# A change to a kernel

A Trainium2 kernel in raw Bass. Each change is traced through the code before it is run; then its result is given, and at the end why.

## The inputs

From the reference program:

~~~python
D_MODEL = 1024
BATCH = 1
SEQ = 512
DEPTH = 2
N_MIXERS = 2
N_GLA_LAYERS = (DEPTH + 1) // 2
N_SWA_LAYERS = DEPTH // 2
GLA_HEADS = 4
GLA_DK = D_MODEL // 2
GLA_DV = D_MODEL
GLA_HK = GLA_DK // GLA_HEADS
GLA_HV = GLA_DV // GLA_HEADS
GLA_GATE_RANK = 16
GLA_GATE_NORMALIZER = 16.0
GLA_CHUNK = 64
GLA_IN = 2 * GLA_DK + 2 * GLA_DV + GLA_GATE_RANK
SWA_HEAD_DIM = 64
SWA_Q_HEADS = D_MODEL // SWA_HEAD_DIM
SWA_GROUP = 8
SWA_KV_HEADS = SWA_Q_HEADS // SWA_GROUP
SWA_WINDOW = 128
SWA_BLOCK = SWA_WINDOW
SWA_IN = (SWA_Q_HEADS + 2 * SWA_KV_HEADS) * SWA_HEAD_DIM
D_FF = 4 * D_MODEL
NORM_EPS = 1e-6
POOL_WINDOWS = (2, 4, 8, 16)
POOL_GROUP = D_MODEL // 8
POOL_WIDTH = POOL_GROUP * len(POOL_WINDOWS)
SSM_D_INNER = D_MODEL
SSM_HEAD_DIM = 64
SSM_HEADS = SSM_D_INNER // SSM_HEAD_DIM
SSM_GROUPS = 2
SSM_STATE = 128
SSM_CONV = 4
SSM_CHUNK = 128
SSM_CONV_DIM = SSM_D_INNER + 2 * SSM_GROUPS * SSM_STATE
EVEN_IN = POOL_WIDTH + SSM_D_INNER + SSM_CONV_DIM + SSM_HEADS
def setup_inputs(seed=0):
    out = dict(first_inputs(seed))
    for name, value in second_inputs(seed + 1).items():
        if name != "x":
            out[name + "_2"] = value
    return out
def setup_inputs(seed=0):
    import zlib
    import numpy as np
    out = dict(_drawn_inputs(seed))
    spreads = {}
    factors = {'gla_b_gate_up': 8.0,
     'swa_sinks': 7.274,
     'pool_scale_2': 3.714,
     'conv_b_2': 8.0,
     'd_skip_2': 8.0,
     'ssm_norm_w_2': 4.522,
     'q_norm_w_2': 8.0,
     'kv_norm_w_2': 5.023,
     'fgate_b_2': 29.944}
    for name, (base, spread) in spreads.items():
        noise = np.random.default_rng([zlib.crc32(name.encode()), seed]).standard_normal(out[name].shape)
        drawn = base * np.exp(spread * noise) if base else spread * noise
        out[name] = __import__('jax').numpy.asarray(drawn.astype(out[name].dtype))
    for name, factor in factors.items():
        out[name] = (out[name] * factor).astype(out[name].dtype)
    return out
~~~

## The kernel

This version passes the check below. Parts that the changes do not touch are left out, as marked.

~~~python
import itertools
from contextlib import ExitStack
from dataclasses import dataclass
import numpy as np
import concourse.bass as bass
from concourse import mybir
F32 = mybir.dt.float32
F32R = mybir.dt.float32r
U32 = mybir.dt.uint32
BF16 = mybir.dt.bfloat16
ALU = mybir.AluOpType
ACT = mybir.ActivationFunctionType
AX = mybir.AxisListType.X
P = 128
T = 512
NT = 4
D = 1024
NEG = -1.0e30
ALPHA = 4.0 ** 0.25
NS = 6
HEAD = 6
TAIL = 6
RW = 512
ROOM = 72704
C_ID, C_PW, C_TRIB, C_TRI, C_ONE, C_NEGM, C_SWA = 0, 128, 144, 272, 400, 528, 656
NCONST = 912
V_MIXPRE, V_MLPPRE, V_BQ, V_BK, V_PSC, V_CW, V_CB, V_SN, V_QN, V_KN = 0, 16, 32, 40, 42, 46, 94, 106, 114, 118
# ... lines 28 to 61 left out
        self.sem, self.n, self.at = sem, 0, {}
    def tick(self, *key, by=1):
        self.n += by
        if key:
            self.at[key] = self.n
        return by
# ... lines 68 to 72 left out
    def wait_ge(self, sig, *key):
        value = sig.n if not key else sig.at[key] if self.counted else sig.at.get(key, 0)
        if self.passed.get(sig, 0) < value:
            self.passed[sig] = value
            self.e.wait_ge(sig.sem, value)
# ... lines 78 to 83 left out
def program(nc, d, out):
    with ExitStack() as ctx:
# ... lines 86 to 101 left out
        WH = sb("WH", [P, NS, RW], F32R)
        WL = sb("WL", [P, NS, RW], F32R)
        WS = sb("WS", [P, NS, RW])
        CK = sb("CK", [P, NCONST])
        VC = sb("VC", [P, NV])
        ROWS = sb("ROWS", [P, NR_])
        ST = sb("ST", [P, 256])
        JUNK = sb("JUNK", [P, D])
        SM = sb("SM", [P, 3, 4, 8])
        NSINK = sb("NSINK", [P, 16])
        MB = sb("MB", [P, 7 * P], BF16)
        PAIR = sb("PAIR", [96, 16], F32R)
# ... lines 114 to 118 left out
        Y = sb("Y", [P, NT, D])
# ... lines 120 to 122 left out
        PS = [ctx.enter_context(nc.psum_tensor(f"PS{i}", [P, 512], F32)) for i in range(8)]
        def region(prefix, off, limit):
            pos = [off]
            def take(name, shape, dt=F32):
                n = int(np.prod(shape[1:])) * 4
                t = at(prefix + name, pos[0], shape, dt)
                pos[0] += (n + 31) // 32 * 32
                assert pos[0] <= limit, (prefix, name, pos[0] - limit)
                return t
            return take
        IDENT = CK[:, C_ID:C_ID + P]
        TRIB = CK[:, C_TRIB:C_TRIB + P]
        TRI = CK[:, C_TRI:C_TRI + P]
        ONES = CK[:, C_ONE:C_ONE + P]
        NEGM = CK[:, C_NEGM:C_NEGM + P]
        SWAM = CK[:, C_SWA:C_SWA + 2 * P]
        take = region("h_", s_off, s_end)
        HH = take("HH", [P, 16, T], F32R)
# ... lines 141 to 157 stand in the diff
        sKL = take("KL", [P, 2, T], F32R)
        sV = take("V", [P, NT, P])
        sS = take("S", [P, 6, 512])
        sPT = take("PT", [P, 4, 512])
        take = region("e_", s_off, s_end)
# ... lines 163 to 167 left out
        ePH = take("PH", [P, 4, T], F32R)
        ePL = take("PL", [P, 4, T], F32R)
# ... lines 170 to 176 stand in the diff
        eDF = take("DF", [P, 2, T])
        eACC1 = TB[:, :, :].rearrange("p a (b n) -> p (a b) n", b=2)
        eST = JUNK[:, :].rearrange("p (g n) -> p g n", g=2)
# ... lines 180 to 183 left out
        take = region("o_", s_off, s_end)
# ... lines 185 to 195 left out
        take = region("og_", gb_off, gb_end)
        oS = take("S", [P, 4, 512])
        oPT = take("PT", [P, 2, 512])
        mm = Sig(ctx.enter_context(nc.semaphore("matmul_done")))
        sc = Sig(ctx.enter_context(nc.semaphore("scalar_done")))
        ve = Sig(ctx.enter_context(nc.semaphore("vector_done")))
        po = Sig(ctx.enter_context(nc.semaphore("pool_done")))
        hi = Sig(ctx.enter_context(nc.semaphore("weight_hi_rounded")))
        lo = Sig(ctx.enter_context(nc.semaphore("weight_lo_rest")))
        landed = [Sig(ctx.enter_context(nc.semaphore(f"weight_landed{i}"))) for i in range(NS)]
        ld = {n: Sig(ctx.enter_context(nc.semaphore("ld_" + n))) for n in (
            "x0", "x1", "x2", "x3", "ident", "vecs", "const", "rows", "gate_up", "gains0", "gains1", "bands",
            "ln_mix0", "ln_ffn0", "rope", "key_rope", "ln_mix1", "ln_ffn1")}
        stored = Sig(ctx.enter_context(nc.semaphore("stored")))
        sigs = [mm, sc, ve, po, hi, lo, stored, *landed, *ld.values()]
# ... lines 211 to 216 stand in the diff
        def row(ap, n):
            return ap.rearrange("(o n) -> o n", o=1).broadcast_to((P, n))
# ... lines 219 to 230 left out
        def load(e, name, *pieces):
            for o, i in pieces:
                e.dma_start(o, i).then_inc(ld[name].sem, ld[name].tick(0, by=16))
        def weight_in(e, w, i):
            if i >= len(stream):
                return
            if i >= NS:
                w.wait_ge(lo, i - NS)
# ... lines 239 to 244 left out
        def weight_hi(e, w, i):
# ... lines 246 to 251 left out
            e.activation(WH[:, s, 0:n], WS[:, s, 0:n], ACT.Copy).then_inc(hi.sem, hi.tick(i))
        def weight_lo(e, w, i):
            if i >= len(stream):
# ... lines 255 to 270 stand in the diff
                if kind == "F":
                    return e.matmul(PS[b][0:mw, cs], weight[:, s, m * mw:(m + 1) * mw], x[:, cs], start=start, stop=stop,
                                    skip_group_check=head is not None)
                return e.matmul(PS[b][:, 0:n], x[:, m * P:(m + 1) * P], weight[:, s, 0:n], start=start, stop=stop,
                                skip_group_check=head is not None)
# ... lines 276 to 281 stand in the diff
                one(kc, m, WL, xh)
                return one(kc, m, WH, xl, stop=kc == nk - 1)
            def count(kc):
                n = width(i0 + kc)
                return (n + mw - 1) // mw if kind == "F" else NT
            k0 = 0
            if head is not None:
                k0 = HEAD
                for half in range(2):
# ... lines 291 to 294 left out
                    for kcs in (range(HEAD - 2), range(HEAD - 2, HEAD)):
                        for kc in kcs:
# ... lines 297 to 299 left out
                            for m in ms:
                                if kc == 0 and held.get(banks[m]):
                                    w.wait_ge(*held[banks[m]])
# ... lines 303 to 308 left out
                for kc in range(HEAD):
                    w.wait_ge(lo, i0 + kc)
# ... lines 311 to 315 left out
            for kc in range(k0, k1):
                w.wait_ge(lo, i0 + kc)
# ... lines 318 to 321 left out
                for m in range(n):
                    if kc == 0 and held.get(banks[m]):
                        w.wait_ge(*held[banks[m]])
                    q = three(kc, m)
                    if kc == nk - 1:
                        q.then_inc(mm.sem, mm.tick("done", name, m))
# ... lines 328 to 342 left out
                        q.then_inc(mm.sem, mm.tick("done", name, m))
# ... lines 344 to 347 left out
        def run(steps):
            for _ in steps:
                pass
# ... lines 351 to 361 left out
        def act_feat(e, w, name, half, banks, gain, free, js=range(4)):
            hs = slice(256 * half, 256 * half + 256)
            for j in js:
# ... lines 365 to 371 left out
                else:
                    w.wait_ge(ve, "vecs")
                    for c in range(2):
                        e.activation(AH[:, 2 * j + c, hs], p[:, 256 * c:256 * c + 256], ACT.Copy,
                                     scale=vcol(gain + 2 * j + c)).then_inc(sc.sem, sc.tick("feat", name, half, j))
        def dve_feat(e, w, name, half, banks, gain, free, js=range(4)):
# ... lines 378 to 394 left out
        def feats(name):
            return lambda kc, half, rest=True: [(ve, "feat", name, half, kc) if rest else (sc, "feat", name, half, kc // 2)]
# ... lines 397 to 410 left out
        def pe_rms_close(e, w, name, wsrc, nk, xs, ready, held, evict="sum", head=None):
# ... lines 412 to 464 left out
        def act_rms_close(e, w, name, nk, other, gain, normed, free, head=None):
# ... lines 466 to 491 left out
        def dve_rms_close(e, w, name, other, w_row, wtok, gain, normed, free, head=None):
# ... lines 493 to 574 left out
        def dve_ln_close(e, w, name, b0, b1, scale, g, b_, gtok, free, last=False):
# ... lines 576 to 594 left out
        def act_ln_close(e, w, name, nk, b1, free, last=False):
# ... lines 596 to 696 left out
        def pe_ffn(e, w, name, layer, o, ready, held, mid):
            wg, wu, wd = d["ffn_w_gate_2"][layer], d["ffn_w_up_2"][layer], d["ffn_w_down_2"][layer]
            sets = itertools.cycle(ffn_banks(o))
            for part, (g0, g1) in enumerate(FFN):
                for g in range(g0, g1):
                    b = next(sets)
                    def src(kc, g=g):
# ... lines 704 to 710 left out
                src = lambda cg: cols(wd[g0 * 256:g1 * 256, :], cg * 512, 512)
# ... lines 712 to 747 left out
        def dve_ffn(e, w, name, o, head, gtok, last):
            sets = itertools.cycle(ffn_banks(o))
            for part, (g0, g1) in enumerate(FFN):
                for g in range(g0, g1):
# ... lines 752 to 754 left out
                    for m in range(2):
# ... lines 756 to 764 left out
                        e.tensor_tensor(HL[:, j, :], HT[:, k, :], HH[:, j, :].bitcast(F32), ALU.subtract).then_inc(
# ... lines 766 to 773 left out
                for cg in range(2):
                    for t in range(NT):
                        x = X[:, t, cg * 512:(cg + 1) * 512]
                        w.wait_ge(mm, "done", f"{name}.dn{cg}", t)
                        e.scalar_tensor_tensor(x, x, ALPHA, PS[b[cg][t]][:, :], ALU.mult, ALU.add).then_inc(
# ... lines 779 to 789 left out
        gA, gB = BB, BA
        gC = gB[1:] + gB[:1]
        gD = [gB[1], gB[2], gB[0], gB[3]]
# ... lines 793 to 799 stand in the diff
            return (3 * h + k) % 4
        def g_slot_free(h, k):
            j = g_slot(h, k)
            for h0 in range(h - 1, -1, -1):
                for k0 in range(3):
                    if g_slot(h0, k0) == j:
                        return [(po, "qdec", h0), (ve, "kinv", h0), (ve, "kend", h0)][k0]
            return (ve, "vecs")
        def pe_gla(e, w, held):
            def first_half():
                pe_feat(e, w, "n0", y_tile, lambda t: (ve, "hn", "n0", t), 0, BA, held)
            def second_half():
                pe_feat(e, w, "n0", y_tile, lambda t: (ve, "hn", "n0", t), 1, BA, held)
            w.wait_ge(ld["vecs"], 0)
            w.wait_ge(ld["ident"], 0)
            e.transpose(PS[0][:, 0:NV], TB[0:NV, 0, 0:P], CK[0:NV, C_ID:C_ID + NV]).then_inc(mm.sem, mm.tick("vecs"))
            held[0] = (ve, "vecs")
            first_half()
            run(gemm(e, w, "gla.q", "F", cols(gw, 0, 512), 8, AHL, gA, feats("n0"), held, head=second_half))
            for h in range(4):
# ... lines 820 to 834 stand in the diff
                if kc in (2, 3):
                    gate_in(2 * kc - 4)
# ... lines 837 to 839 left out
            def decays(h):
# ... lines 841 to 843 left out
                w.wait_ge(ld["const"], 0)
# ... lines 845 to 847 left out
                held[b] = (ve, "tocome", h)
            for kc in gemm(e, w, "gla.v0", "T", cols(gw, 1024, 512), 8, AHL, gA, feats("n0"), held):
                if kc in DECAY_STEP:
                    decays(DECAY_STEP[kc])
            for t in range(NT):
                held[gA[t]] = (sc, "v", t, 0)
# ... lines 854 to 860 stand in the diff
                held[b] = (ve, "kendt", t)
            for kc in gemm(e, w, "gla.v1", "T", cols(gw, 1536, 512), 8, AHL, gB, feats("n0"), held):
                if kc in END_STEP:
                    end_keys(END_STEP[kc])
# ... lines 865 to 891 stand in the diff
                    b, oc = gOUT[h], slice((h % 2) * 256, (h % 2) * 256 + 256)
# ... lines 893 to 925 stand in the diff
                return (ve, "gated", t, 1)
            def second_gated():
# ... lines 928 to 930 left out
            pe_rms_close(e, w, "gla.out", lambda cg: cols(d["gla_w_out"][0], cg * 512, 512), 8, AHL, feats("gla.o"),
                         held, evict="put", head=second_gated)
            pe_feat(e, w, "gla.out", y_tile, lambda t: (ve, "hn", "gla.out", t), 0, BA, held)
        def act_gla(e, w):
            load(e, "ident", (CK[:, 0:C_PW + 16], d["k_const"][:, 0:C_PW + 16]))
# ... lines 936 to 942 stand in the diff
            for i in range(4):
                weight_hi(e, w, i)
            act_feat(e, w, "n0", 0, BA, V_MIXPRE, [], range(2))
            for t in range(2, 4):
                w.wait_ge(ld[f"x{t}"], 0)
                act_sumsq(e, w, "n0", t)
                weight_hi(e, w, t + 2)
            act_feat(e, w, "n0", 0, BA, V_MIXPRE, [], range(2, 4))
            act_feat(e, w, "n0", 1, BA, V_MIXPRE, [])
            run(weight_steps(weight_hi, e, w, "gla.q", 8))
            w.wait_ge(ld["const"], 0)
            e.activation(MB[:, 0:2 * P], SWAM, ACT.Copy).then_inc(sc.sem, sc.tick())
# ... lines 955 to 974 stand in the diff
            def decays(h):
                b, j = gB[h], [g_slot(h, k) for k in range(3)]
                w.wait_ge(mm, "cum", h)
                w.wait_ge(*g_slot_free(h, 0))
# ... lines 979 to 984 stand in the diff
                if kc in DECAY_STEP:
                    decays(DECAY_STEP[kc])
            def values(cg, banks):
                for t in range(NT):
                    w.wait_ge(mm, "done", f"gla.v{cg}", t)
                    e.activation(Y[:, t, cg * 512:(cg + 1) * 512], PS[banks[t]][:, :], ACT.Copy).then_inc(
# ... lines 991 to 998 stand in the diff
                for h in range(4):
                    w.wait_ge(sc)
                    e.activation(JUNK[:, 0:256], PS[gOUT[h]][:, (h % 2) * 256:(h % 2) * 256 + 256], ACT.Square,
                                 accum_out=ST[:, 80 + h:81 + h]).then_inc(sc.sem, sc.tick("gsq", t))
            def gate(t, cg):
                w.wait_ge(mm, "done", f"gla.g{cg}", t)
                e.activation(gG[:, t, cg * 512:(cg + 1) * 512], PS[gA[t]][:, :], ACT.Silu).then_inc(
# ... lines 1006 to 1019 left out
            act_rms_close(e, w, "gla.out", 8, None, V_MLPPRE, True, [(mm, "done", "gla.out.1", 3)],
                          head=lambda: act_feat(e, w, "gla.o", 1, gD, None, []))
        def dve_gla(e, w):
# ... lines 1023 to 1032 left out
            dve_feat(e, w, "n0", 1, BA, V_MIXPRE, [])
            e.tensor_tensor(PAIR[:, :], CK[0:96, C_ID:C_ID + 16], CK[0:96, C_ID + 32:C_ID + 48], ALU.add).then_inc(
                ve.sem, ve.tick("pair"))
            w.wait_ge(ld["rows"], 0)
            e.tensor_scalar(NSINK[:, :], ROWS[:, R_SINK:R_SINK + 16], -1.0, None, ALU.mult).then_inc(
# ... lines 1038 to 1054 stand in the diff
                w.wait_ge(sc, "inv", h)
                e.tensor_copy(gBL[:, 0, h, :], b3[:, :, 63]).then_inc(ve.sem, ve.tick("last", h))
                w.wait_ge(ve, "last", h)
                w.wait_ge(*g_slot_free(h, 2))
                e.tensor_tensor(gE[j[2]].rearrange("p (n c) -> p n c", c=64),
                                gBL[:, 0, h, :].rearrange("p (n o) -> p n o", o=1).broadcast_to((P, 8, 64)), b3,
# ... lines 1061 to 1070 stand in the diff
                    ve.sem, ve.tick("kendt", t))
            def scores(t):
                w.wait_ge(mm, "att", t)
# ... lines 1074 to 1094 stand in the diff
                    ve.sem, ve.tick("gms", t))
                w.wait_ge(po, "grstd", t)
                for h in range(4):
                    e.scalar_tensor_tensor(Y[:, t, h * 256:(h + 1) * 256],
# ... lines 1099 to 1101 left out
            def product(t, cg):
                o, y = gG[:, t, cg * 512:(cg + 1) * 512], Y[:, t, cg * 512:(cg + 1) * 512]
                w.wait_ge(sc, "gate", t, cg)
                w.wait_ge(ve, "normed", t, 3)
# ... lines 1106 to 1114 stand in the diff
                    product(1, 0)
            for t in range(NT):
# ... lines 1117 to 1119 left out
                    product(3, 0)
            dve_feat(e, w, "gla.o", 0, gD, None, [(mm, "done", "gla.g1", 3)])
# ... lines 1122 to 1127 stand in the diff
            for t in range(2, 4):
                pool_norm_mid(e, w, "n0", t)
            w.wait_ge(ve, "hn", "n0", 3)
# ... lines 1131 to 1133 left out
            e.memset(gAT[:, :, :, :], 0.0).then_inc(po.sem, po.tick("zero"))
            run(weight_steps(weight_lo, e, w, "gla.r", 8))
            run(weight_steps(weight_lo, e, w, "gla.k", 8))
# ... lines 1137 to 1143 stand in the diff
            run(weight_steps(weight_lo, e, w, "gla.v1", 8))
            def normed(t):
                w.wait_ge(ve, "gms", t)
                e.tensor_tensor(ST[:, 84:88], ST[:, 80:84], CK[:, C_PW:C_PW + 4], ALU.pow).then_inc(
# ... lines 1148 to 1199 left out
        def pe_attention(e, w, A, held, steps):
            n, name = A.n, A.name
            for u in steps:
# ... lines 1203 to 1224 left out
                if 0 <= v < n:
                    G, c, H = A.pairs[v]
                    for par in range(2):
                        b, S = A.tb + par, A.scores(v, par)
# ... lines 1229 to 1236 left out
                if 0 <= v < n:
# ... lines 1238 to 1246 left out
                    for i in range(0, H, per):
                        for kb in range(nk):
                            for par in range(2):
                                o = PS[b][64 * par:64 * par + 64, (c + i) * P:(c + i + per) * P]
                                q = e.matmul(o.rearrange("p (h n) -> p h n", h=per), G.v(2 * (c + i) + par, kb),
                                             p4[par][:, i:i + per, kb, :], start=kb == 0, stop=kb == nk - 1,
                                             skip_group_check=True)
# ... lines 1254 to 1256 left out
        def act_attention(e, w, A, steps):
            n, name = A.n, A.name
            for u in steps:
                G = A.ends(u - 4)
# ... lines 1261 to 1278 left out
                if u < n:
                    G, c, H = A.pairs[u]
                    W, gs, b = G.W, G.i % 3, A.sb + 2 * (u % 2)
                    for par in range(2):
                        S = A.scores(u, par)
# ... lines 1284 to 1286 left out
                        for i in range(H):
                            h = 2 * (c + i) + par
                            e.activation(S[:, i * W:(i + 1) * W], PS[b + par][:, i * W:(i + 1) * W], ACT.Exp,
                                         bias=SM[:, gs, 1, h:h + 1], scale=G.scale,
                                         accum_out=SM[:, gs, 2, h:h + 1]).then_inc(sc.sem, sc.tick("exp", name, u, par))
# ... lines 1292 to 1294 left out
        def dve_attention(e, w, A, steps):
            n, name = A.n, A.name
            for u in steps:
# ... lines 1298 to 1339 left out
                G = A.ends(u - 4)
# ... lines 1341 to 1355 left out
        def swa_group(t, kv):
            W = P if t == 0 else 2 * P
# ... lines 1358 to 1393 left out
        def act_swa(e, w):
            act_feat(e, w, "mlp0", 1, BA, V_MIXPRE + 8, [])
            w.wait_ge(ve, "vecs")
            def q_out(g):
                for m in range(4):
                    c = 4 * g + m
                    w.wait_ge(mm, "done", f"swa.q{g}", m)
                    for z in range(2):
                        r = slice(64 * z, 64 * z + 64)
                        e.activation(sQ[r, 2 * c + z, :], PS[(BB, BA)[g][m]][r, :], ACT.Identity,
                                     bias=VC[r, V_BQ + c:V_BQ + c + 1]).then_inc(sc.sem, sc.tick("swa.q", c))
# ... lines 1405 to 1455 left out
            e.activation(t1, z, ACT.Abs).then_inc(sc.sem, sc.tick(name, "abs"))
            w.wait_ge(sc, name, "abs")
            e.activation(t1, t1, ACT.Exp, scale=-1.0).then_inc(sc.sem, sc.tick(name, "exp"))
            w.wait_ge(ve, name, "rest")
            e.activation(ln, u, ACT.Ln).then_inc(sc.sem, sc.tick(name, "ln"))
# ... lines 1461 to 1474 left out
        ew = d["even_w_in_2"][0]
        eA, eB = BB, BA
        eX0 = eA[1:] + eA[:1]
        DTF = [eDT[:, j, :] for j in range(10)]
        DT = [a.rearrange("p (t e) -> p t e", t=NT) for a in DTF]
# ... lines 1480 to 1495 left out
        def pe_even(e, w, held):
            run(gemm(e, w, "ev.u", "T", cols(ew, 0, 512), 8, AHL, eA, feats("mlp1"), held,
                     head=lambda: pe_feat(e, w, "mlp1", x_tile, lambda t: (ve, "x", "mlp1", t), 1, BA, held)))
            for t in range(NT):
                held[eA[t]] = (ve, "u", t)
            def pool_mean(g):
                b, gs = eA[g], slice(g * P, (g + 1) * P)
                w.wait_ge(*held[b])
                w.wait_ge(ld["bands"], 0)
# ... lines 1505 to 1517 left out
            for kc in gemm(e, w, "ev.bc", "F", cols(ew, 2560, 512), 8, AHL, eB, feats("mlp1"), held):
# ... lines 1519 to 1526 left out
                elif kc == 4:
                    pool_mix(2)
                    pool_mix(3)
            for m in range(4):
# ... lines 1531 to 1545 stand in the diff
                b = eB[1 + g]
                w.wait_ge(*held[b])
# ... lines 1548 to 1571 left out
            def xs_tokens(c):
# ... lines 1573 to 1577 left out
                q.then_inc(mm.sem, mm.tick("xs", c))
# ... lines 1579 to 1599 left out
            def products(g):
# ... lines 1601 to 1603 left out
                for t in range(NT):
                    ts = slice(t * P, (t + 1) * P)
# ... lines 1606 to 1631 left out
            for u in range(18):
# ... lines 1633 to 1640 left out
                if u < 16:
# ... lines 1642 to 1647 left out
                    e.matmul(PS[b][:, :], PAIR[:, u:u + 1].broadcast_to((96, P)), eAR[:, :], start=True, stop=False,
                             skip_group_check=True)
                    e.matmul(PS[b][:, :], MB[:, 2 * P:3 * P], MB[:, 3 * P:7 * P], start=False, stop=True,
                             skip_group_check=True).then_inc(mm.sem, mm.tick("seg", u))
# ... lines 1652 to 1673 left out
        def act_even(e, w):
# ... lines 1675 to 1687 left out
            def taps(c):
# ... lines 1689 to 1693 left out
                e.activation(eCV[:, c % 4, :], PS[conv_bank(c)][:, :], ACT.Identity, bias=vcol(V_CB + c),
                             scale=vcol(V_CW + 36 + c)).then_inc(sc.sem, sc.tick("tap", c))
# ... lines 1696 to 1749 left out
            def squares(g):
                for t in range(NT):
                    w.wait_ge(ve if g and t < 2 else po, "yz", g, t)
                    w.wait_ge(sc)
                    e.activation(GB[:, 2, 0:512], Y[:, t, g * T:(g + 1) * T], ACT.Square, accum_out=stc(g, t)).then_inc(
                        sc.sem, sc.tick("ysq", g, t))
            for u in range(18):
                if u < 16:
                    w.wait_ge(mm, "seg", u)
                    w.wait_ge(ve, "na")
                    w.wait_ge(mm, "done", "ev.z1", 3)
                    if u > 2:
                        w.wait_ge(ve, "m", u - 3)
                    for t in range(NT):
                        e.activation(eL[:, u % 3, t, :], PS[eA[2 + u % 2]][:, t * P:(t + 1) * P], ACT.Exp,
                                     bias=DT[6][:, t, u:u + 1]).then_inc(sc.sem, sc.tick("l", u))
# ... lines 1766 to 1773 left out
        def dve_even(e, w):
# ... lines 1775 to 1777 left out
            for t in range(NT):
                w.wait_ge(mm, "done", "ev.u", t)
                e.tensor_copy(U[:, t, :], PS[eA[t]][:, :]).then_inc(ve.sem, ve.tick("u", t))
            def pool_mean(g):
# ... lines 1782 to 1784 left out
                e.tensor_copy(eDF[:, g % 2, :], PS[eA[g]][:, :]).then_inc(ve.sem, ve.tick("mean", g))
            def pool_mix(g):
                w.wait_ge(sc, "mix", g)
                e.scalar_tensor_tensor(ePL[:, g, :], PS[eA[g]][:, :], vcol(V_PSC + g), ePH[:, g, :].bitcast(F32), ALU.mult,
                                       ALU.subtract).then_inc(ve.sem, ve.tick("mix", g))
# ... lines 1790 to 1794 left out
            def taps(c):
                acc, p = eCV[:, c % 4, :], PS[conv_bank(c)]
                w.wait_ge(sc, "tap", c)
                for j in range(1, 4):
                    e.scalar_tensor_tensor(acc[:, j:T], p[:, 0:T - j], vcol(V_CW + 12 * (3 - j) + c), acc[:, j:T], ALU.mult,
                                           ALU.add).then_inc(ve.sem, ve.tick("conv", c))
                    if j < 3:
                        w.wait_ge(ve)
# ... lines 1803 to 1809 stand in the diff
            e.tensor_tensor(DT[0], PS[eB[0]][:, 0:64].rearrange("p (t e) -> p t e", t=NT),
                            ROWS[:, R_DTB:R_DTB + 16].rearrange("p (o e) -> p o e", o=1).broadcast_to((P, NT, 16)),
                            ALU.add).then_inc(ve.sem, ve.tick("softplus", "z"))
            dve_log1p(e, w, "softplus", DTF[1], DTF[2], DTF[3], DTF[4])
            e.scalar_tensor_tensor(DTF[0], DTF[0], 0.0, DTF[4], ALU.max, ALU.add).then_inc(ve.sem, ve.tick("step"))
# ... lines 1815 to 1826 left out
            e.tensor_tensor(DTF[4], PS[eB[3]][:, 64:128], DTF[2], ALU.subtract).then_inc(ve.sem, ve.tick("tocome"))
            e.tensor_copy(DTF[5], PS[eB[3]][:, 64:128]).then_inc(ve.sem, ve.tick("total"))
            e.tensor_scalar(DTF[6], DTF[2], -1.0, None, ALU.mult).then_inc(ve.sem, ve.tick("na"))
            def xs_tokens(c):
# ... lines 1831 to 1836 left out
                w.wait_ge(mm, "xs", c)
                e.tensor_tensor(pair(eXS[:, :, cs]), p4, dt, ALU.mult).then_inc(ve.sem, ve.tick("xs", c))
# ... lines 1839 to 1846 left out
            e.tensor_tensor(eAR[32:48, :], PS[eA[3]][0:16, :], eAR[0:16, :].bitcast(F32), ALU.subtract).then_inc(
                ve.sem, ve.tick("rows"))
            def state_in(t, g):
                w.wait_ge(mm, "state_in", g, t)
                if t == 0:
                    e.tensor_copy(eST[:, g, :], PS[eA[0]][:, :]).then_inc(ve.sem, ve.tick("st", g, t))
                else:
                    w.wait_ge(po, "stdec", g, t)
                    e.tensor_tensor(eST[:, g, :], PS[eA[0]][:, :], eST[:, g, :], ALU.add).then_inc(
# ... lines 1856 to 1867 left out
            def add(g, t):
# ... lines 1869 to 1953 left out
        F = [oF[:, j, :].rearrange("p (t e) -> p t e", t=NT) for j in range(4)]
# ... lines 1955 to 2245 left out
            pe_feat(e, w, "mlp1", x_tile, lambda t: (ve, "x", "mlp1", t), 0, BA, held)
# ... lines 2247 to 2302 left out
        for engine in (tensor, scalar, vector, gpsimd, sync):
# ... lines 2304 to 2354 left out
~~~

## The check

Each version is built for the chip and then run in the instruction-level simulator with its race detector on. The run must end, and the outputs must be finite and agree with the reference within bounds. A version can fail by a data race, a semaphore race, a deadlock, NaN or inf, wrong values, a read of memory that it has not written, or a refusal by the build. The simulator fills memory that was never written with NaN and refuses most reads of bytes that still belong to an earlier tile.

## Change 1, to the kernel above

~~~diff
--- before.py
+++ after.py
@@ -141,17 +141,19 @@
         HL = take("HL", [P, 16, T], F32R)
         HT = take("HT", [P, 2, T])
         take = region("g_", s_off, s_end)
-        gQ = take("Q", [P, 4, T])
+        gQX = take("QX", [P, 4, NT, 192])
         gK = take("K", [P, 4, T])
-        gKI = take("KI", [P, 4, T])
-        gKE = take("KE", [P, NT, 4, P])
+        gKXF = take("KX", [P, 4 * NT * 192])
+        gKX = gKXF[:, :].rearrange("p (h t c) -> p h t c", h=4, t=NT)
+        gLN = gKXF[:, 0:NT * T].rearrange("p (t n) -> p t n", t=NT)
         gLA = take("LA", [P, NT, T])
+        gKE = gLA[:, :, :].rearrange("p t (h a) -> p t h a", h=4)
         gG = take("G", [P, NT, D])
-        gS = take("S", [P, 2, 4, 256])
+        gS = take("S", [P, 4, 256])
         gAT = take("AT", [P, 2, 4, P])
-        gGLT = JUNK[0:16, T:2 * T]
-        gWG = take("WG", [16, T])
-        gBL = take("BL", [P, 2, 4, 8])
+        gRK = take("RK", [P, T], F32R)
+        gWG = take("WG", [P, T], F32R)
+        gBL = take("BL", [P, 3, 4, 8])
         take = region("s_", s_off, s_end)
         sQ = take("Q", [P, 16, T], F32R)
         sKH = take("KH", [P, 2, T], F32R)
@@ -170,7 +172,7 @@
         eBAND = take("BAND", [P, 12, P])
         ePW = take("PW", [P, 4, P])
         eDT = take("DT", [P, 10, 64])
-        eAT = take("AT", [16, T])
+        eAT = take("AT", [48, T])
         eAR = take("AR", [96, T], F32R)
         take = region("eg_", gb_off, gb_end)
         eACC0 = take("ACC0", [P, NT, T])
@@ -211,6 +213,7 @@
         BA, BB = [0, 1, 2, 3], [4, 5, 6, 7]
         AHL = [(AH[:, k, :], AL[:, k, :]) for k in range(8)]
         stream = []
+        beside = set()
         first = {}
         def cols(w, c0, n):
             return lambda kc: [(0, n, w[kc * P:(kc + 1) * P, c0:c0 + n])]
@@ -255,16 +258,22 @@
                 return
             n, s = width(i), i % NS
             w.wait_ge(hi, i)
+            if i in beside:
+                e.tensor_tensor(WH[:, s, 32:48], WS[:, s, 32:48], WH[:, s, 32:48].bitcast(F32),
+                                ALU.subtract).then_inc(lo.sem, lo.tick(i))
+                return
             e.tensor_tensor(WL[:, s, 0:n], WS[:, s, 0:n], WH[:, s, 0:n].bitcast(F32),
                             ALU.subtract).then_inc(lo.sem, lo.tick(i))
         def weight_steps(put, e, w, name, nk, k0=0):
             for kc in range(k0, nk):
                 put(e, w, first[name] + kc + NS)
                 yield kc
-        def gemm(e, w, name, kind, src, nk, xs, banks, ready, held, mw=P, head=None, tail=0):
+        def gemm(e, w, name, kind, src, nk, xs, banks, ready, held, mw=P, head=None, tail=0, narrow=False):
             if name not in first:
                 first[name] = len(stream)
                 stream.extend(src(kc) for kc in range(nk))
+                if narrow:
+                    beside.update(range(first[name], first[name] + nk))
             i0 = first[name]
             def one(kc, m, weight, x, cs=slice(0, T), start=False, stop=False):
                 s, n, b = (i0 + kc) % NS, width(i0 + kc), banks[m]
@@ -276,6 +285,8 @@
             def three(kc, m):
                 xh, xl = xs[kc]
                 one(kc, m, WH, xh, start=kc == 0)
+                if narrow:
+                    return one(kc, m, WH, xl, stop=kc == nk - 1)
                 if kind == "F":
                     one(kc, m, WH, xl)
                     return one(kc, m, WL, xh, stop=kc == nk - 1)
@@ -793,7 +804,11 @@
         gOUT = [gB[3], gB[3], gB[0], gB[0]]
         gE = [TB[:, j // 2, (j % 2) * 512:(j % 2) * 512 + 512] for j in range(4)]
         gw = d["gla_w_in"][0]
-        trib_u = TRIB.bitcast(U32).rearrange("p (o c) -> p o c", o=1).broadcast_to((P, 4, P))
+        tri_u = TRI.bitcast(U32).rearrange("p (o c) -> p o c", o=1).broadcast_to((P, 4, P))
+        def halves(ap):
+            return ap.rearrange("p (t z c) -> p t z c", t=NT, z=2)
+        def outer(buf, h):
+            return buf[:, h, :, :].rearrange("p t (z c) -> p t z c", c=64)[:, :, 0::2, :]
         END_STEP = {4: 0, 5: 1, 6: 2, 7: 3}
         DECAY_STEP = {3: 0, 4: 1, 6: 2, 7: 3}
         def g_slot(h, k):
@@ -820,15 +835,15 @@
                 held[gA[h]] = (ve, "q", h)
             def rsrc(kc):
                 r = slice(kc * P, (kc + 1) * P)
-                return [(0, 16, gw[r, 3072:3088]), (16, 112, gw[r, 0:112])]
-            run(gemm(e, w, "gla.r", "F", rsrc, 8, AHL, [gB[0]], feats("n0"), held))
+                return [(0, 16, gw[r, 3072:3088]), (16, 16, gw[r, 0:16]), (32, 16, gw[r, 3072:3088]), (48, 80, gw[r, 16:96])]
+            run(gemm(e, w, "gla.r", "F", rsrc, 8, AHL, [gB[0]], feats("n0"), held, narrow=True))
             held[gB[0]] = (ve, "rank")
             def gate_in(t):
                 b = gA[t]
                 w.wait_ge(ve, "rank")
-                w.wait_ge(ld["gate_up"], 0)
+                w.wait_ge(ve, "gate_up")
                 w.wait_ge(*held[b])
-                e.matmul(PS[b][:, :], gGLT[:, t * P:(t + 1) * P], gWG[:, :], start=True, stop=True).then_inc(
+                e.matmul(PS[b][:, :], gRK[:, t * P:(t + 1) * P], gWG[:, :], start=True, stop=True).then_inc(
                     mm.sem, mm.tick("gate", t))
                 held[b] = (ve, "gate", t)
             for kc in gemm(e, w, "gla.k", "F", cols(gw, 512, 512), 8, AHL, gC, feats("n0"), held):
@@ -854,7 +869,7 @@
             def end_keys(t):
                 b = gA[t]
                 w.wait_ge(*held[b])
-                w.wait_ge(ve, "kend", 3)
+                w.wait_ge(ve, "kdec", 3)
                 for h in range(4):
                     q = e.transpose(PS[b][:, h * P:(h + 1) * P], gK[:, h, t * P:(t + 1) * P], IDENT)
                 q.then_inc(mm.sem, mm.tick("kend", t))
@@ -865,27 +880,28 @@
             for t in range(NT):
                 held[gB[t]] = (sc, "v", t, 1)
             def scores(t):
-                ts, b = slice(t * P, (t + 1) * P), gB[0]
+                b = gB[0]
                 w.wait_ge(*held[b])
                 w.wait_ge(po, "qdec", 3)
-                w.wait_ge(ve, "kinv", 3)
+                w.wait_ge(ve, "kdec", 3)
                 for h in range(4):
-                    q = e.matmul(PS[b][:, h * P:(h + 1) * P], gKI[:, h, ts], gQ[:, h, ts], start=True, stop=True)
+                    for z in range(2):
+                        q = e.matmul(PS[b][:, h * P + 64 * z:h * P + 64 * z + 64], gKX[:, h, t, 64 * z:64 * z + P],
+                                     gQX[:, h, t, 128 * z:128 * z + 64], start=True, stop=True)
                 q.then_inc(mm.sem, mm.tick("att", t))
                 held[b] = (ve, "att", t)
-            def state(n):
-                t, rs = n // 2, slice(64 * (n % 2), 64 * (n % 2) + 64)
+            def state(t):
                 for h in range(4):
                     b = gB[1 + h // 2]
                     if h % 2 == 0:
                         w.wait_ge(*held[b])
                         w.wait_ge(ve, "kendt", t)
                         w.wait_ge(sc, "v", 3, 1)
-                    q = e.matmul(PS[b][:, (h % 2) * 256:(h % 2) * 256 + 256], gKE[rs, t, h, :],
-                                 Y[rs, t, h * 256:(h + 1) * 256], start=True, stop=True)
+                    q = e.matmul(PS[b][:, (h % 2) * 256:(h % 2) * 256 + 256], gKE[:, t, h, :],
+                                 Y[:, t, h * 256:(h + 1) * 256], start=True, stop=True)
                     if h % 2 == 1:
-                        q.then_inc(mm.sem, mm.tick("state", n, h // 2))
-                        held[b] = (ve, "state", n, h)
+                        q.then_inc(mm.sem, mm.tick("state", t, h // 2))
+                        held[b] = (ve, "state", t, h)
             def outputs(t):
                 k = t % 2
                 for h in range(4):
@@ -893,33 +909,29 @@
                     if h % 2 == 0:
                         w.wait_ge(*held[b])
                     w.wait_ge(ve, "att", t)
-                    e.matmul(PS[b][:, oc], gAT[:, k, h, :], Y[:, t, h * 256:(h + 1) * 256], start=True, stop=False,
-                             skip_group_check=True)
-                    for n in (2 * t, 2 * t + 1):
-                        if n > 0:
-                            w.wait_ge(ve, "state", n - 1, 3)
-                            e.matmul(PS[b][64 * (n % 2):64 * (n % 2) + 64, oc], gQ[:, h, n * 64:n * 64 + 64],
-                                     gS[:, n % 2, h, :], start=False, stop=True, skip_group_check=True).then_inc(
-                                         mm.sem, mm.tick("gout", t))
+                    q = e.matmul(PS[b][:, oc], gAT[:, k, h, :], Y[:, t, h * 256:(h + 1) * 256], start=True, stop=t == 0,
+                                 skip_group_check=True)
+                    if t:
+                        w.wait_ge(ve, "state", t - 1, 3)
+                        q = e.matmul(PS[b][:, oc], gQX[:, h, t, 0:P], gS[:, h, :], start=False, stop=True,
+                                     skip_group_check=True)
+                    q.then_inc(mm.sem, mm.tick("gout", t))
                     held[b] = (ve, "normed", t, h)
             for kc in gemm(e, w, "gla.g0", "T", cols(gw, 2048, 512), 8, AHL, gA, feats("n0"), held, tail=1):
                 if kc in (0, 4):
                     scores(kc // 4)
-                    state(kc // 2)
+                    state(kc // 4)
                 elif kc in (1, 5):
                     outputs(kc // 4)
-                elif kc in (2, 6):
-                    state(kc // 2 if kc == 6 else 1)
             for t in range(NT):
                 held[gA[t]] = (sc, "gate", t, 0)
             for kc in gemm(e, w, "gla.g1", "T", cols(gw, 2560, 512), 8, AHL, gA, feats("n0"), held, tail=2):
                 if kc in (0, 4):
                     scores(2 + kc // 4)
-                    state(4 + kc // 2)
+                    if kc == 0:
+                        state(2)
                 elif kc in (1, 5):
                     outputs(2 + kc // 4)
-                elif kc == 2:
-                    state(5)
             for t in range(NT):
                 held[gA[t]] = (sc, "gate", t, 1)
             def gated(t):
@@ -936,7 +948,8 @@
             load(e, "vecs", (TB[0:NV, 0, 0:P], d["k_vecs"]))
             load(e, "const", (CK[:, C_PW + 16:], d["k_const"][:, C_PW + 16:]))
             load(e, "rows", (ROWS[:, :], row(d["k_rows"], NR_)))
-            load(e, "gate_up", (gWG[:, :], d["gla_w_gate_up"][0, :, :]))
+            w.wait_ge(po, "gate_up0")
+            load(e, "gate_up", *[(gE[2][32 * j:32 * j + 16, :], d["gla_w_gate_up"][0, :, :]) for j in range(4)])
             for t in range(2):
                 w.wait_ge(ld[f"x{t}"], 0)
                 act_sumsq(e, w, "n0", t)
@@ -955,20 +968,25 @@
             w.wait_ge(ld["ident"], 0)
             e.activation(MB[:, 2 * P:3 * P], IDENT, ACT.Copy).then_inc(sc.sem, sc.tick("masks"))
             load(e, "gains0", (GB[:, 0, :], row(d["ln_mix_post"][0], D)), (GB[:, 1, :], row(d["ln_mlp_post"][0], D)))
+            w.wait_ge(ld["gate_up"], 0)
+            e.activation(gWG[:, :], gE[2], ACT.Copy).then_inc(sc.sem, sc.tick("gate_up"))
             run(weight_steps(weight_hi, e, w, "gla.r", 8))
+            w.wait_ge(mm, "done", "gla.r", 0)
+            w.wait_ge(po, "rank0")
+            e.activation(gRK[0:16, :], PS[gB[0]][0:16, :], ACT.Copy).then_inc(sc.sem, sc.tick("rank"))
             for kc in weight_steps(weight_hi, e, w, "gla.k", 8):
                 if kc == 4:
                     for t in range(NT):
                         w.wait_ge(ve, "gate", t)
-                        e.activation(gKI[:, t, :], gLA[:, t, :], ACT.Abs).then_inc(sc.sem, sc.tick("abs", t))
+                        e.activation(gLN[:, t, :], gLA[:, t, :], ACT.Abs).then_inc(sc.sem, sc.tick("abs", t))
                 elif kc == 5:
                     for t in range(NT):
                         w.wait_ge(sc, "abs", t)
-                        e.activation(gKI[:, t, :], gKI[:, t, :], ACT.Exp, scale=-1.0).then_inc(sc.sem, sc.tick("exp", t))
+                        e.activation(gLN[:, t, :], gLN[:, t, :], ACT.Exp, scale=-1.0).then_inc(sc.sem, sc.tick("exp", t))
                 elif kc == 6:
                     for t in range(NT):
                         w.wait_ge(sc, "exp", t)
-                        e.activation(gKI[:, t, :], gKI[:, t, :], ACT.Ln, bias=1.0).then_inc(sc.sem, sc.tick("ln", t))
+                        e.activation(gLN[:, t, :], gLN[:, t, :], ACT.Ln, bias=1.0).then_inc(sc.sem, sc.tick("ln", t))
             for h in range(4):
                 w.wait_ge(mm, "done", "gla.k", h)
                 e.activation(gK[:, h, :], PS[gC[h]][:, :], ACT.Copy).then_inc(sc.sem, sc.tick("k", h))
@@ -979,6 +997,8 @@
                 e.activation(gE[j[0]], PS[b][:, :], ACT.Exp, scale=1.0 / 16).then_inc(sc.sem, sc.tick("dec", h))
                 w.wait_ge(*g_slot_free(h, 1))
                 e.activation(gE[j[1]], PS[b][:, :], ACT.Exp, scale=-1.0 / 16).then_inc(sc.sem, sc.tick("inv", h))
+                w.wait_ge(ve, "last", h)
+                e.activation(gBL[:, 1, h, :], gBL[:, 0, h, :], ACT.Exp, scale=1.0 / 16).then_inc(sc.sem, sc.tick("chunkdec", h))
                 w.wait_ge(ve, "tocome", h)
                 e.activation(gE[j[2]], gE[j[2]], ACT.Exp, scale=1.0 / 16).then_inc(sc.sem, sc.tick("end", h))
             for kc in weight_steps(weight_hi, e, w, "gla.v0", 8):
@@ -991,8 +1011,6 @@
                         sc.sem, sc.tick("v", t, cg))
             values(0, gA)
             run(weight_steps(weight_hi, e, w, "gla.v1", 8))
-            w.wait_ge(ve, "tocome", 3)
-            e.activation(gBL[:, 1, :, :], gBL[:, 0, :, :], ACT.Exp, scale=1.0 / 16).then_inc(sc.sem, sc.tick("chunkdec"))
             values(1, gB)
             def squares(t):
                 w.wait_ge(mm, "gout", t)
@@ -1038,17 +1056,25 @@
                 ve.sem, ve.tick("nsink"))
             for h in range(4):
                 w.wait_ge(mm, "done", "gla.q", h)
-                e.tensor_scalar(gQ[:, h, :], PS[gA[h]][:, :], 128.0 ** -0.5, None, ALU.mult).then_inc(
+                e.tensor_scalar(outer(gQX, h), halves(PS[gA[h]][:, :]), 128.0 ** -0.5, None, ALU.mult).then_inc(
                     ve.sem, ve.tick("q", h))
+            w.wait_ge(sc, "gate_up")
+            e.tensor_tensor(gWG[64:80, :], gE[2][64:80, :], gWG[64:80, :].bitcast(F32), ALU.subtract).then_inc(
+                ve.sem, ve.tick("gate_up"))
             w.wait_ge(mm, "done", "gla.r", 0)
-            e.tensor_copy(gGLT, PS[gB[0]][0:16, :]).then_inc(ve.sem, ve.tick("rank"))
+            w.wait_ge(po, "rank0")
+            w.wait_ge(sc, "rank")
+            e.tensor_copy(gRK[64:80, :], PS[gB[0]][0:16, :]).then_inc(ve.sem, ve.tick())
+            e.tensor_copy(gRK[96:112, :], PS[gB[0]][32:48, :]).then_inc(ve.sem, ve.tick())
+            e.tensor_tensor(gRK[32:48, :], PS[gB[0]][0:16, :], gRK[0:16, :].bitcast(F32), ALU.subtract).then_inc(
+                ve.sem, ve.tick("rank"))
             for t in range(NT):
                 w.wait_ge(mm, "gate", t)
                 e.tensor_tensor(gLA[:, t, :], PS[gA[t]][:, :], ROWS[:, R_BG:R_BG + 512], ALU.add).then_inc(
                     ve.sem, ve.tick("gate", t))
             for t in range(NT):
                 w.wait_ge(sc, "ln", t)
-                e.scalar_tensor_tensor(gLA[:, t, :], gLA[:, t, :], 0.0, gKI[:, t, :], ALU.min, ALU.subtract).then_inc(
+                e.scalar_tensor_tensor(gLA[:, t, :], gLA[:, t, :], 0.0, gLN[:, t, :], ALU.min, ALU.subtract).then_inc(
                     ve.sem, ve.tick("loga", t))
             for h in range(4):
                 b3, j = PS[gB[h]][:, :].rearrange("p (n c) -> p n c", c=64), [g_slot(h, k) for k in range(3)]
@@ -1061,10 +1087,20 @@
                                 ALU.subtract).then_inc(ve.sem, ve.tick("tocome", h))
                 w.wait_ge(sc, "k", h)
                 w.wait_ge(ve, "loga", 3)
-                e.tensor_tensor(gKI[:, h, :], gK[:, h, :], gE[j[1]], ALU.mult).then_inc(ve.sem, ve.tick("kinv", h))
+                e.tensor_tensor(outer(gKX, h), halves(gK[:, h, :]), halves(gE[j[1]]), ALU.mult).then_inc(
+                    ve.sem, ve.tick("kinv", h))
                 w.wait_ge(sc, "end", h)
                 w.wait_ge(ve, "kinv", h)
                 e.tensor_tensor(gK[:, h, :], gK[:, h, :], gE[j[2]], ALU.mult).then_inc(ve.sem, ve.tick("kend", h))
+                w.wait_ge(ve, "kend", h)
+                ka, dec = halves(gK[:, h, :])[:, :, 0, :], gBL[:, 1, h, :].rearrange("p (t z) -> p t z", z=2)
+                e.tensor_copy(gKX[:, h, :, 64:128], ka).then_inc(ve.sem, ve.tick("kcross", h))
+                w.wait_ge(sc, "chunkdec", h)
+                w.wait_ge(ve, "kcross", h)
+                e.tensor_tensor(ka, ka, dec[:, :, 1:2].broadcast_to((P, NT, 64)), ALU.mult).then_inc(
+                    ve.sem, ve.tick("kdec", h))
+                e.tensor_tensor(gBL[:, 2, h, 0:4], dec[:, :, 0], dec[:, :, 1], ALU.mult).then_inc(
+                    ve.sem, ve.tick("tiledec", h))
             for t in range(NT):
                 w.wait_ge(mm, "kend", t)
                 e.tensor_copy(gKE[:, t, :, :].rearrange("p h a -> p (h a)"), PS[gA[t]][:, :]).then_inc(
@@ -1074,21 +1110,20 @@
                 w.wait_ge(po, "zero")
                 if t > 1:
                     w.wait_ge(mm, "gout", t - 2)
-                e.copy_predicated(gAT[:, t % 2, :, :], trib_u, PS[gB[0]][:, :].rearrange("p (h c) -> p h c", h=4)).then_inc(
+                e.copy_predicated(gAT[:, t % 2, :, :], tri_u, PS[gB[0]][:, :].rearrange("p (h c) -> p h c", h=4)).then_inc(
                     ve.sem, ve.tick("att", t))
-            def state(n):
+            def state(t):
                 for h in range(4):
-                    o, pin = gS[:, (n + 1) % 2, h, :], PS[gB[1 + h // 2]][:, (h % 2) * 256:(h % 2) * 256 + 256]
-                    w.wait_ge(mm, "state", n, h // 2)
-                    if n == 0:
-                        e.tensor_copy(o, pin).then_inc(ve.sem, ve.tick("state", n, h))
+                    o, pin = gS[:, h, :], PS[gB[1 + h // 2]][:, (h % 2) * 256:(h % 2) * 256 + 256]
+                    w.wait_ge(mm, "state", t, h // 2)
+                    if t == 0:
+                        e.tensor_copy(o, pin).then_inc(ve.sem, ve.tick("state", t, h))
                         continue
-                    w.wait_ge(sc, "chunkdec")
-                    w.wait_ge(ve, "state", n - 1, 3)
-                    if n > 1:
-                        w.wait_ge(mm, "gout", (n - 1) // 2)
-                    e.scalar_tensor_tensor(o, gS[:, n % 2, h, :], gBL[:, 1, h, n:n + 1], pin, ALU.mult, ALU.add).then_inc(
-                        ve.sem, ve.tick("state", n, h))
+                    w.wait_ge(ve, "tiledec", 3)
+                    w.wait_ge(ve, "state", t - 1, 3)
+                    w.wait_ge(mm, "gout", t)
+                    e.scalar_tensor_tensor(o, o, gBL[:, 2, h, t:t + 1], pin, ALU.mult, ALU.add).then_inc(
+                        ve.sem, ve.tick("state", t, h))
             def normed(t):
                 w.wait_ge(sc, "gsq", t)
                 e.tensor_scalar(ST[:, 80:84], ST[:, 80:84], 1.0 / 256, 1e-6, ALU.mult, ALU.add).then_inc(
@@ -1106,9 +1141,8 @@
                 e.tensor_tensor(o, o, y, ALU.mult).then_inc(ve.sem, ve.tick("gated", t, cg))
             for t in range(NT):
                 scores(t)
-                state(2 * t)
                 if t < 3:
-                    state(2 * t + 1)
+                    state(t)
                 normed(t)
                 if t == 2:
                     product(0, 0)
@@ -1122,6 +1156,8 @@
             dve_rms_close(e, w, "gla.out", None, GB[:, 0, :], (ld["gains0"], 0), V_MLPPRE, True,
                           [(mm, "done", "gla.out.1", 3)], head=lambda: dve_feat(e, w, "gla.o", 1, gD, None, []))
         def pool_gla(e, w):
+            e.memset(gE[2], 0.0).then_inc(po.sem, po.tick("gate_up0"))
+            e.memset(gRK[:, :].bitcast(F32), 0.0).then_inc(po.sem, po.tick("rank0"))
             for t in range(2):
                 w.wait_ge(ld["ident"], 0)
                 pool_norm_mid(e, w, "n0", t)
@@ -1137,7 +1173,11 @@
             def decays(h):
                 w.wait_ge(sc, "dec", h)
                 w.wait_ge(ve, "q", h)
-                e.tensor_tensor(gQ[:, h, :], gQ[:, h, :], gE[g_slot(h, 0)], ALU.mult).then_inc(po.sem, po.tick("qdec", h))
+                dec = halves(gE[g_slot(h, 0)])
+                e.tensor_tensor(outer(gQX, h), outer(gQX, h), dec, ALU.mult).then_inc(po.sem, po.tick("qchunk", h))
+                w.wait_ge(po, "qchunk", h)
+                e.tensor_tensor(gQX[:, h, :, 64:128], gQX[:, h, :, 128:192], dec[:, :, 0, 63:64].broadcast_to((P, NT, 64)),
+                                ALU.mult).then_inc(po.sem, po.tick("qdec", h))
             for kc in weight_steps(weight_lo, e, w, "gla.v0", 8):
                 if kc in DECAY_STEP:
                     decays(DECAY_STEP[kc])
@@ -1531,15 +1571,17 @@
                 held[eB[m]] = (ve, "conv", 8 + m)
             def dsrc(kc):
                 r = slice(kc * P, (kc + 1) * P)
-                return [(0, 16, ew[r, 3072:3088]), (16, 112, ew[r, 1536:1648])]
-            run(gemm(e, w, "ev.dt", "F", dsrc, 8, AHL, [eA[0]], feats("mlp1"), held))
+                return [(0, 16, ew[r, 3072:3088]), (16, 16, ew[r, 1536:1552]), (32, 16, ew[r, 3072:3088]),
+                        (48, 80, ew[r, 1552:1632])]
+            run(gemm(e, w, "ev.dt", "F", dsrc, 8, AHL, [eA[0]], feats("mlp1"), held, narrow=True))
             held[eA[0]] = (ve, "dtrow")
             def dt_tokens():
                 b = eB[0]
                 w.wait_ge(*held[b])
                 w.wait_ge(ve, "dtrow")
                 for t in range(NT):
-                    q = e.transpose(PS[b][:, t * 16:(t + 1) * 16], eAT[:, t * P:(t + 1) * P], CK[0:16, C_ID:C_ID + 16])
+                    q = e.matmul(PS[b][:, t * 16:(t + 1) * 16], eAT[:, t * P:(t + 1) * P], PAIR[0:48, :].bitcast(F32), start=True,
+                                 stop=True)
                 q.then_inc(mm.sem, mm.tick("dt"))
                 held[b] = (ve, "softplus", "z")
             def b_tokens(g):
@@ -1803,7 +1845,7 @@
             taps(8)
             taps(9)
             w.wait_ge(mm, "done", "ev.dt", 0)
-            e.tensor_copy(eAT[:, :], PS[eA[0]][0:16, :]).then_inc(ve.sem, ve.tick("dtrow"))
+            e.tensor_copy(eAT[:, :], PS[eA[0]][0:48, :]).then_inc(ve.sem, ve.tick("dtrow"))
             taps(10)
             taps(11)
             w.wait_ge(mm, "dt")
~~~

### Trace

1. The hunks in order.
- Region `g_`: gQX and gKX rows of 192, gLN over gKX, gKE over gLA, one gS, new gRK, gWG on 128 rows, gBL with 3 planes. eAT grows to 48 rows.
- `beside`, `weight_lo` and `narrow`: a gemm whose columns 32:48 of WH hold the weight rest.
- PE: rsrc, gate_in, end_keys, scores, state by tile, outputs.
- ACT: gate_up load into gE[2], gWG rounding, gRK[0:16], chunkdec per h.
- DVE: gQX, gWG and gRK parts, kinv, kcross, kdec, tiledec, `tri_u`, state.
- Pool: two memsets, qchunk and qdec.
- The even mixer: dsrc, dt_tokens through PAIR, dtrow.

2. Space. The old `g_` was 5·8192 + 16384 + 8192 + 4096 + 2048 + 256 = 71936 bytes per partition. The new one is 12288 + 8192 + 12288 + 8192 + 16384 + 4096 + 4096 + 2048 + 2048 + 384 = 70016. It shrinks, so the region's assert still holds. eAT grows only in partitions.

3. Narrow gemm. The pieces are 16+16+16+80 = 128 columns. `weight_hi` rounds all 128 columns. `weight_lo` then turns WH[:, s, 32:48] into WS − WH, in place, after `w.wait_ge(hi, i)`. Could PE read columns 32:48 before that? `w.wait_ge(lo, i0 + kc)` stands before `three(kc, m)`, and no head is passed. Rows 0:16 get W_hi·(xh+xl) and rows 32:48 get W_lo·(xh+xl); their sum is the wanted product. `stop=kc == nk - 1` sits on the last of the two matmuls. `beside` is filled in gemm, and `for engine in (tensor, scalar, vector, gpsimd, sync)` traces the tensor engine first. The DMA lines that walk the pieces are left out.

4. Gate operand gWG. Pool clears gE[2]; ACT waits `po, "gate_up0"` and issues four DMAs of 16 each, so `at[0]` is 64. The wait is for all 64, which agrees with the Trainium skill's DMA page that only the full count means every transfer has landed. Rows 0:16, 32:48, 64:80 and 96:112 hold W; the others hold 0. ACT rounds to gWG. DVE, after `sc, "gate_up"`, makes rows 64:80 the rest; both SBUF inputs start at partition 64, one quadrant.

5. Who next writes gE[2], which is TB[:, 1, 0:512]? Slot (3h+k)%4 is 2 first for h=0, k=2: DVE's "tocome". DVE has by then waited `sc, "inv", 0`, a later ACT increment than "gate_up", so ACT's read is over; the other reader is DVE itself, whose wait for `ve, "last", 0` before "tocome" covers that earlier read. The vecs load lies in TB[:, 0, 0:P]. Other early uses of TB, if any, are in lines left out.

6. gRK. The memset covers all 128 rows; ACT and DVE both wait `po, "rank0"`. ACT writes rows 0:16 from the bank, and DVE waits `sc, "rank"` before it reads that bank, so no bank collision arises. Rows 64:80 = hi, 96:112 = PS[32:48], 32:48 = PS[0:16] − hi. The sum over 128 rows is hi·Wh + lo·Wh + hi·Wl + rest·Wh, the split product. PE waits `ve, "rank"`, the third DVE increment, and `ve, "gate_up"`. Start partitions 0, 32, 64 and 96 agree with the quadrants.

7. Is there a cycle round ACT's wait for `mm, "done", "gla.r", 0`? ACT has by then issued hi for indices first[r]+6..13, so all eight r weights are rounded; Pool's lo does not wait for "rank". PE asks for "rank" only inside gla.k. No cycle appears.

8. gLN is the first 2048 of gKX's 3072 floats. "kinv" writes gKX after `w.wait_ge(ve, "loga", 3)`, and loga 3 is the last reader of gLN, itself behind ACT's "ln". The alias is closed.

9. gKE over gLA. "kendt" for t=0 writes gLA[:, 0]. PE's cumulative matmuls read gLA for all four h. DVE waits `mm, "kend", t`; PE issues those transposes after `ve, "kdec", 3`, which follows `sc, "inv", 3` and `mm, "cum", 3`. MATMULs complete in program order according to the Trainium skill's TensorE page, and the semaphore chain orders it anyway.

10. Keys, h=0. `outer` picks columns 0:64 and 128:192. DVE: last → tocome → kinv → kend → kcross into 64:128 → kdec. kcross waits for kend, and kdec waits for both chunkdec and kcross, so the copy holds A keys decayed only to the end of A. ACT's chunkdec waits `ve, "last", h`, and DVE's "last" waits only `inv`, already issued by ACT; then "end" waits tocome. No cycle. Slot releases by kinv, kend and qdec still name the last readers.

11. Queries. Pool writes columns 0:64 and 128:192, waits "qchunk", then writes 64:128 as B queries times exp at position 63 of A. The slot is released by "qdec", after both reads. Shapes [P, 4, 2, 64] need three free dimensions; the engines' tensor layout has room for them.

12. Scores. z=0: keys 0:128 against columns 0:64; z=1: keys 64:192 against 128:192. Rows 0:64 of the second block are A keys at A's end times B queries at their own decay: the right cross term. Rows 64:128 of the first block are future keys, to be dropped by TRI. TRI's contents are built outside the printed lines; if it is s ≤ t like a whole-tile TRIB, the mask fits. All 192 columns have writers before the wait on `qdec 3` and `kdec 3`.

13. State. Tile t: A keys times the decay of chunk 2t+1, B keys to their end, 128-row contraction. tiledec[t] = dec(2t)·dec(2t+1). t=0 copies; t=1 computes S·tiledec[1] + pin; t=2 likewise; t=3 is never built. That is the recurrence the outputs need, with gQX[0:128] carrying A's decay in its B half.

14. With one gS, could state(1) overwrite what outputs(1) reads? `w.wait_ge(mm, "gout", t)` closes it: the key holds the value of the last of four increments. Cycle check at t=1: outputs(1) needs att 1, state 0 and normed 0; DVE has issued all three before state(1). For t=2: att 2, state 1, normed 1, also earlier.

15. Y[:, t] is overwritten by normed(t), after gsq t, after gout t. PE issues state(t) at kc 0 or 4 and outputs(t) at 1 or 5, so both readers precede. In each output bank h's start and accumulate finish before the next h starts, so a second clear of bits harms nothing.

16. dt. eAT takes PS[0:48]. PAIR[p, j] is 1 at p=j and p=32+j, so rows 16:32 meet zeros and hi + rest are summed. PAIR is written early on DVE, before "dtrow", which PE waits for. The four 16-column matmuls do not overlap.

17. No fault was found. The riskiest access is the single gS, closed by `w.wait_ge(mm, "gout", t)`; next is gKE over gLA, closed by the wait on "kdec" 3. What remains open are lines left out: the piece DMAs, early users of TB and TRI's contents. The forecast is that it passes.

Verdict before the run: it passes the check (chance of passing: 83 in 100).

### Result

The version passed the check. It also gave the right result on a Trainium2 chip.

## Why change 1 passed

A near version failed with a data race:

~~~text
PsumBankConflict: PSUM bank conflict (core 0): Activation READ(PS0) and the earlier DVE READ(PS0) both use PSUM bank 0, partitions 0-31, and nothing orders them: the earlier instruction is DVE instruction #33 and engine Activation is only synchronized with DVE instructions through #25.
Prior Instruction I-16771 : DVE TensorCopy wait:S[matmul_done]>=28 out=[dt.float32r@g_RK_77_set+32768:[[512, 16], [1, 512]]] in=[dt.float32@PS0_set:[[512, 16], [1, 512]]]  update:S[vector_done]++1
[cut]
~~~

From that version to this one:

~~~diff
--- before.py
+++ after.py
@@ -1064,7 +1064,7 @@
             w.wait_ge(mm, "done", "gla.r", 0)
             w.wait_ge(po, "rank0")
+            w.wait_ge(sc, "rank")
             e.tensor_copy(gRK[64:80, :], PS[gB[0]][0:16, :]).then_inc(ve.sem, ve.tick())
             e.tensor_copy(gRK[96:112, :], PS[gB[0]][32:48, :]).then_inc(ve.sem, ve.tick())
-            w.wait_ge(sc, "rank")
             e.tensor_tensor(gRK[32:48, :], PS[gB[0]][0:16, :], gRK[0:16, :].bitcast(F32), ALU.subtract).then_inc(
                 ve.sem, ve.tick("rank"))
~~~

The place that could most easily have broken is PS0 after the narrow gemm, since `gA, gB = BB, BA` makes `gB[0]` bank 0. Two engines drain it. ACT issues `e.activation(gRK[0:16, :], PS[gB[0]][0:16, :], ACT.Copy)`, and DVE copies `PS[gB[0]][0:16, :]` into `gRK[64:80, :]`. Both wait for the same `mm, "done", "gla.r", 0`, which orders neither against the other.

This version puts `w.wait_ge(sc, "rank")` ahead of DVE's first copy, so ACT's read has finished. In the near version that wait stood only before the subtraction. The message names the pair: an Activation read of PS0 against DVE #33, a TensorCopy waiting only on `S[matmul_done]>=28`. Its output offset 32768 is 64 × 512, so it is `gRK[64:80, :]`. The second copy reads partitions 32:48, another quadrant.

The rule is in the message and in the Trainium skill's PSUM page: two engines may not be in one bank and 32-partition quadrant at once. The page measured the error for ScalarE and VectorE reads paired, and warns that colliding reads mostly return wrong data. The near version on a chip: not run.

The later hazards hold by printed waits, such as `w.wait_ge(mm, "gout", t)` before the single gS is overwritten.

The trace in hindsight. The forecast was right. Step 6 decided it: "DVE waits `sc, "rank"` before it reads that bank, so no bank collision arises" is the line by which the near version differs, though step 17 named gS and gKE as the riskiest accesses instead.

Step 12 is false in "Rows 64:128 of the first block are future keys": gKX columns 64:128 hold A keys decayed to A's end, by the "kcross" copy. They only stand in the rows of future keys, and the mask must drop them.

Steps 3, 5, 9 and 12 rested partly on left-out lines: the piece DMAs, early users of TB, the cumulative matmuls and TRI's contents. The pass settles these for the runs made.

To carry over. When a change lets a second engine drain a PSUM bank, check that the two engines' accesses to each bank and 32-partition quadrant are ordered by a wait between them, reads against reads included; a shared wait on the matmul does not order them.
